# A change to a kernel

A Trainium2 kernel in raw Bass. Each change is traced through the code before it is run; then its result is given, and at the end why.

## The inputs

From the reference program:

~~~python
D_MODEL = 1024
BATCH = 1
SEQ = 128
DEPTH = 1
DEC_BATCH = 1
DEC_SEQ = 1024
PAST_LEN = 128
F32 = jnp.float32
GRID_W = 64
EPS = 1e-6
NEG = -1e30
M_HEADS = 4
M_WIDTH = D_MODEL // 2
M_DH = M_WIDTH // M_HEADS
M_CHUNK = 64
A_HEADS = 8
A_KV = 2
A_REP = A_HEADS // A_KV
A_DH = (D_MODEL // 2) // A_HEADS
WINDOW = 128
BLOCK = 128
ROPE_BASE = 10000.0
IN_SIZES = (M_WIDTH, M_WIDTH, M_WIDTH, M_WIDTH, 4 * M_HEADS, A_HEADS * A_DH, A_KV * A_DH, A_KV * A_DH)
IN_COLS = 4 * M_WIDTH + 4 * M_HEADS + (A_HEADS + 2 * A_KV) * A_DH
N_KEYS = 128
N_EXPERTS = N_KEYS * N_KEYS
P_HEADS = 8
P_DKEY = 256
P_HALF = P_DKEY // 2
P_TOPK = 16
P_TOKBLK = 128
kernel_name = 'hybrid_mlstm_swa_peer_diffusion_step'
_drawn_inputs = setup_inputs
def setup_inputs(seed: int = 0) -> dict:
    key = jax.random.key(seed)
    ks = jax.random.split(key, 28)
    def nrm(k, shape, s=1.0):
        return (s * jax.random.normal(k, shape)).astype(F32)
    gate_base = jnp.tile(jnp.repeat(jnp.array([0.0, 3.0], F32), M_HEADS), 2)
    return {
        'x_prompt': nrm(ks[0], (BATCH, SEQ, D_MODEL)),
        'x_sample': nrm(ks[1], (DEC_BATCH, DEC_SEQ, D_MODEL)),
        'c': nrm(ks[2], (DEC_BATCH, D_MODEL)),
        'cache_attn_k': nrm(ks[3], (DEC_BATCH, DEPTH, PAST_LEN, A_KV, A_DH)),
        'cache_attn_v': nrm(ks[4], (DEC_BATCH, DEPTH, PAST_LEN, A_KV, A_DH)),
        'state_mlstm_C': nrm(ks[5], (DEC_BATCH, DEPTH, 2, M_HEADS, M_DH, M_DH)),
        'state_mlstm_n': nrm(ks[6], (DEC_BATCH, DEPTH, 2, M_HEADS, M_DH)),
        'state_mlstm_m': nrm(ks[7], (DEC_BATCH, DEPTH, 2, M_HEADS)),
        'c_ctx': nrm(ks[8], (D_MODEL,)),
        'w_ada': nrm(ks[9], (DEPTH, D_MODEL, 6 * D_MODEL), D_MODEL ** -0.5),
        'b_ada': nrm(ks[10], (DEPTH, 6 * D_MODEL), 0.01),
        'norm1_g': 1.0 + nrm(ks[11], (DEPTH, D_MODEL), 0.05),
        'norm2_g': 1.0 + nrm(ks[12], (DEPTH, D_MODEL), 0.05),
        'w_in': nrm(ks[13], (DEPTH, D_MODEL, IN_COLS), D_MODEL ** -0.5),
        'b_gates': gate_base + nrm(ks[14], (DEPTH, 4 * M_HEADS), 0.5),
        'mh_norm_g': 1.0 + nrm(ks[15], (DEPTH, M_WIDTH), 0.05),
        'q_norm_g': 1.0 + nrm(ks[16], (DEPTH, A_DH), 0.05),
        'k_norm_g': 1.0 + nrm(ks[17], (DEPTH, A_DH), 0.05),
        'sink_logits': nrm(ks[18], (DEPTH, A_HEADS)),
        'w_out': nrm(ks[19], (DEPTH, D_MODEL, D_MODEL), D_MODEL ** -0.5),
        'peer_w_q': nrm(ks[20], (DEPTH, D_MODEL, P_HEADS * P_DKEY), D_MODEL ** -0.5),
        'peer_sub_a': nrm(ks[21], (DEPTH, N_KEYS, P_HALF), P_HALF ** -0.5),
        'peer_sub_b': nrm(ks[22], (DEPTH, N_KEYS, P_HALF), P_HALF ** -0.5),
        'peer_u': nrm(ks[23], (DEPTH, N_EXPERTS, D_MODEL), D_MODEL ** -0.5),
        'peer_v': nrm(ks[24], (DEPTH, N_EXPERTS, D_MODEL), P_HEADS ** -0.5),
    }
def setup_inputs(seed=0):
    import zlib
    import numpy as np
    out = dict(_drawn_inputs(seed))
    spreads = {}
    factors = {'state_mlstm_C': 5.638,
     'state_mlstm_n': 8.0,
     'state_mlstm_m': 8.0,
     'mh_norm_g': 3.198,
     'q_norm_g': 7.988,
     'sink_logits': 44.354}
    for name, (base, spread) in spreads.items():
        noise = np.random.default_rng([zlib.crc32(name.encode()), seed]).standard_normal(out[name].shape)
        drawn = base * np.exp(spread * noise) if base else spread * noise
        out[name] = __import__('jax').numpy.asarray(drawn.astype(out[name].dtype))
    for name, factor in factors.items():
        out[name] = (out[name] * factor).astype(out[name].dtype)
    return out
~~~

## The kernel

This version passes the check below. Parts that the changes do not touch are left out, as marked.

~~~python
from contextlib import ExitStack
from itertools import chain
import numpy as np
import concourse.bass as bass
from concourse import mybir
ALU = mybir.AluOpType
ACT = mybir.ActivationFunctionType
AX = mybir.AxisListType
F32 = mybir.dt.float32
U32 = mybir.dt.uint32
P = 128
D = 1024
KD = D // P
TILES = 9
COND = 2
MH, MW = 4, 512
AH, AKV, ADH = 8, 2, 64
QKH = AH + AKV
PH, TOPK = 8, 16
SLOTS = PH * TOPK
GROUP = 8
NSIDE = 2 * PH
# ... lines 23 to 29 left out
NC = 2
# ... lines 31 to 36 left out
    def __init__(self, eng, sem, per=0, t=0, tick=None):
# ... lines 38 to 55 left out
def conditioning(nc, g, io):
# ... lines 57 to 59 left out
    with ExitStack() as ctx:
        def sb(name, shape, dt=F32):
            return ctx.enter_context(nc.sbuf_tensor(name, shape, dt))
# ... lines 63 to 81 left out
        with nc.Block() as block:
            @block.sync
            def _(sp):
# ... lines 85 to 88 left out
            def _(act):
# ... lines 90 to 110 left out
            def _(pool):
# ... lines 112 to 119 left out
            def _(pe):
# ... lines 121 to 137 left out
                for i, dst in enumerate((shiftT, scaleT)):
# ... lines 139 to 144 left out
            def _(dve):
# ... lines 146 to 238 left out
def gate_columns(pe, g, dst, d, ti, ends):
    end = P - 1 if d == 0 else 0
    side = slice(32 * d, 32 * d + MH)
    for h in range(MH if ends else 0):
        pe.matmul(dst[:, P + h:P + h + 1], g.sel[side, h, :],
                  g.inter[side, ti * P + end:ti * P + end + 1], start=True, stop=True)
# ... lines 245 to 260 left out
def back_rows(dve, g, c):
# ... lines 262 to 275 left out
    for r in range(2):
        part = slice(32 * r, 32 * r + MH)
        end = P - 1 if r == 0 else 0
        last = dve.tensor_tensor(g.ends[part, r], chunks(g.inter[part, :])[:, :, end].unsqueeze(1).to_broadcast([MH, MH, TILES]),
                                 g.ident[part, part].unsqueeze(2).to_broadcast([MH, MH, TILES]), ALU.mult)
    last.then_inc(g.s_rows, 1)
def project_in(nc, g, io):
# ... lines 283 to 286 left out
    with ExitStack() as ctx:
        def sb(name, shape, dt=F32):
            return ctx.enter_context(nc.sbuf_tensor(name, shape, dt))
# ... lines 290 to 301 left out
        heads = sb("in_heads", [P, QKH * ADH + AKV * ADH + 4 * MH])
# ... lines 303 to 322 left out
        s_xr = sem("in_x_rms_ready")
# ... lines 324 to 330 left out
        s_xn = sem("in_xn_ready")
# ... lines 332 to 356 left out
        with nc.Block() as block:
            @block.sync
            def _(sp):
# ... lines 360 to 433 left out
            def _(pool):
# ... lines 435 to 437 left out
                def normalise(t):
                    pool.wait_ge(s_x, t * 16 + 16)
                    pool.wait_ge(s_xr, t)
                    pool.tensor_tensor(xn[:], xn[:], rms[:, QKH:QKH + 1].to_broadcast([P, D]), ALU.mult).then_inc(s_xn, 1)
                def swap(t):
                    pool.wait_ge(s_normed, t + 1)
                    src = heads[:, 0:QKH * ADH].rearrange("p (h s c) -> p h s c", s=2, c=ADH // 4)
# ... lines 445 to 452 left out
                for d in range(2):
                    pool.tensor_copy(g.rfix[d][:], g.rows[d][:, 0:P]).then_inc(s_xn, 1)
# ... lines 455 to 462 left out
            def _(pe):
                def turn_x(t):
                    pe.wait_ge(s_xn, t)
# ... lines 466 to 474 left out
                def tile(t, par, first=False, last=False):
                    if not first:
                        pe.wait_ge(s_hT0, t)
                        pe.wait_ge(s_hT1, t)
                    for b, (c0, n) in enumerate(((C_A, 512), (C_R, REST), (C_Q, 512), (C_K, 512), (C_V, 512), (C_O, 512))):
                        if first and b != 1:
                            i = max(b - 1, 0)
                            pe.wait_ge(g.s_w_in[i], W_IN_BASE[i] + W_IN_DONE)
                        if b >= 3 or not first:
                            if b < 2:
                                pe.wait_ge(s_za, t * 4 - 2 + b)
                            elif b == 2:
                                pe.wait_ge(s_za, t * 4)
                            elif b < 5:
# ... lines 489 to 491 left out
                        for k in range(KD):
# ... lines 493 to 495 left out
                            if last and k == EACH and b == 3:
                                pe.wait_ge(s_ae, len(PARTS))
                                pe.wait_ge(s_xn, TILES + 1)
# ... lines 499 to 511 left out
                        if b == 4:
                            if not first:
# ... lines 514 to 518 left out
                    if not first:
                        pe.wait_ge(s_aqTe, t)
                        pe.wait_ge(s_attTd, t)
                    for h in range(AH // 2):
                        pe.transpose(aqTp[:, h * P:(h + 1) * P], heads[:, h * P:(h + 1) * P], g.ident[:])
                    mm = pe.transpose(akTp[:, 0:P], heads[:, AH * ADH:QKH * ADH], g.ident[:])
# ... lines 525 to 539 left out
                for t in range(TILES):
                    tile(t, t % 2, first=t == 0, last=t == TILES - 1)
            @block.scalar
            def _(act):
# ... lines 544 to 552 left out
                def tile(t, par, first=False, last=False):
# ... lines 554 to 560 left out
                    if not first:
# ... lines 562 to 572 left out
                    elif not first:
                        gate_logs(act, g, t - 1, s_attTd)
                    if not first:
# ... lines 576 to 584 left out
                    if first:
# ... lines 586 to 613 left out
                for t in range(TILES):
                    tile(t, t % 2, first=t == 0, last=t == TILES - 1)
            @block.vector
            def _(dve):
# ... lines 618 to 629 left out
                def tile(t, par, first=False, seed=False, last=False):
# ... lines 631 to 637 left out
                    if not first:
                        dve.wait_ge(s_attT, t)
                    dve.tensor_copy(heads[:, 0:NQ].rearrange("p (r g d) -> p g r d", g=AKV, d=ADH),
                                    zp[0][:].rearrange("p (g r d) -> p g r d", g=AKV, d=ADH)).then_inc(s_zd, 1)
                    dve.wait_ge(s_z, t * 6 + 2)
                    dve.tensor_copy(heads[:, NQ:NQ + REST], zp[1][:, 0:REST]).then_inc(s_zd, 1)
# ... lines 644 to 646 left out
                    c.link(dve.tensor_tensor(sqh, heads[:, 0:NK], heads[:, 0:NK], ALU.mult))
                    hv = heads[:, 0:NK].rearrange("p (h d) -> p h d", d=ADH)
# ... lines 649 to 653 left out
                    dve.reciprocal(rms[:], rms[:]).then_inc(s_xr, 1)
                    dve.wait_ge(s_xr, t + 1)
                    c.link(dve.tensor_tensor(hv, hv, rms[:, 0:QKH].unsqueeze(2).to_broadcast([P, QKH, ADH]), ALU.mult))
                    if first:
                        dve.wait_ge(s_small, 32)
                        dve.wait_ge(s_gz, 3)
                    dve.tensor_tensor(heads[:, 0:NK], heads[:, 0:NK], g10[:], ALU.mult).then_inc(s_normed, 1)
# ... lines 661 to 666 left out
                    if first:
                        ca.link(dve.tensor_copy(g.new_kv[:], heads[:, NQ:NQ + 2 * AKV * ADH]))
# ... lines 669 to 675 left out
                    dve.tensor_tensor(heads[:, 0:NK], heads[:, 0:NK], turned[:], ALU.add).then_inc(s_rope, 1)
                    dve.wait_ge(s_rope, t + 1)
                    ins = dve.tensor_copy(g.av[:, t + 1, :], heads[:, NK:NK + AKV * ADH])
# ... lines 679 to 693 left out
                    if not first and not last:
# ... lines 695 to 702 left out
                def add_gate_bias(gv):
                    return dve.tensor_tensor(gv, heads[:, (QKH + AKV) * ADH:].rearrange("p (d s r) -> p s d r", d=2, s=2),
# ... lines 705 to 720 left out
                def ada_take(n):
# ... lines 722 to 725 left out
                    elif PARTS[n] == 4:
# ... lines 727 to 735 left out
                for t in range(TILES):
                    tile(t, t % 2, first=t == 0, seed=t == 1, last=t == TILES - 1)
def mix_and_experts(nc, g, io):
    GROUP = 8
    PAIRS = SLOTS // NC
    SUBS = 15
    UNITS = 2 * TILES
    ML = 3 * UNITS
    LEAD = 6
    FIRST = 3
    NG = NSIDE // 4
    TURN = 6
    ROWS = TURN + 11
    PART = TURN + 28
# ... lines 750 to 755 stand in the diff
    FILL = 8
    LOW = -3.0e38
    def tiles(t):
        return (t, 0 if t == 0 else TILES - t)
    def second(t):
        return TURN + 14 if t else LEAD_STEPS - 11
    def parts(t):
# ... lines 763 to 779 stand in the diff
                return half, k - at
        return None, 0
    def due(t, r):
        if t == STREAMED - 1:
            return r < WQ_AT
        return t == 0 and r < SUBS or 17 <= r < 23 or r >= 51 or r % 2
    def pace(t, r):
        if t == STREAMED - 1:
            return int(r < 17 or r >= WQ_AT - 1) + int(r >= 48 and r % 2)
        return 1 + int(t == 0 and r % 8 == 2)
    def buffer_of(m):
        if m < HQ:
            return m % 4
        if m < NSIDE:
            return (0, 1, 4, 5)[m % 4]
# ... lines 795 to 803 left out
    def kv_next(u):
        for v in range(u + 1, UNITS):
# ... lines 806 to 812 left out
    def drive(begin, pair, mixer, route, mlstm):
        cells = mlstm()
        for _ in range(LEAD):
# ... lines 816 to 822 left out
        for k in range(LEAD_STEPS):
            for _ in range(cells_beside(k)):
                next(cells, None)
            next(steps)
        for _ in cells:
            pass
        begin()
        for t in range(TILES):
            left = steps_of(t) - steps_ahead(t) + (PART if t + 1 < TILES else 0)
            for r in range(PAIRS):
                pair(t, r)
                for _ in range(min(pace(t, r), left)):
# ... lines 835 to 838 left out
            for _ in range(left):
                next(steps)
    with ExitStack() as ctx:
        def sb(name, shape, dt=F32, **kw):
            return ctx.enter_context(nc.sbuf_tensor(name, shape, dt, **kw))
# ... lines 844 to 850 left out
        ring = [sb(f"fx_ring{i}", [P, 2 * D]) for i in range(GROUP)]
        h2r1 = [sb(f"fx_h2_1_{i}", [P, D]) for i in range(NC)]
        gate2 = sb("fx_gate2", [P, D])
        h2r = [[sb(f"fx_h2_0_{i}", [P, D]) for i in range(NC)], h2r1]
# ... lines 855 to 866 left out
        x1r = sc[:, 0:NSIDE // 2, :].rearrange("p s k -> p (s k)")
# ... lines 868 to 879 left out
        top = sb("rt_top", [P, PH, TOPK])
        pos = sb("rt_pos", [P, PH, TOPK], U32)
# ... lines 882 to 885 left out
        gsum = sb("rt_gsum", [P, PH])
        gex = sb("rt_gexp", [P, PH, TOPK])
        w_out = g.w_out
        with g.early as early:
            def esb(name, shape, dt=F32):
                return early.enter_context(nc.sbuf_tensor(name, shape, dt, side="right"))
            wq = [esb(f"rt_wq{i}", [P, HALF])[:] for i in range(WQ)] + [x[:] for x in h2r[0]]
# ... lines 893 to 898 left out
            mhg = esb("at_mh_g", [P, KD // 2])
            gate1 = esb("at_gate1", [P, D])
            s = [esb(f"at_s{i}", [P, 4 * P]) for i in range(2)]
            pT = [esb(f"at_pT{i}", [P, 4 * P]) for i in range(2)]
            nmx = esb("at_negmax", [P, AH])
            rs = esb("at_sum", [P, AH])
            mx = esb("at_max", [P, AH])
            es = esb("at_sink_exp", [P, AH])
            hq = esb("at_h_square", [P, MW])
            sg = esb("at_sigmoid", [P, MW])
            hr = esb("at_hrms", [P, MH])
            mix = esb("at_mix", [P, D])
            mixT = esb("at_mixT", [P, KD, P])
            x1 = esb("at_x1", [P, D])
            xn = esb("at_xn", [P, D])
# ... lines 914 to 919 stand in the diff
        qP = [psum(f"rt_qP{i}") for i in range(2)]
        cP = psum("rt_cP", (P, 4, P))
        sT = acc[0][:].rearrange("p (h n) -> p h n", n=P)
        oE = acc[0][:].rearrange("p (h n) -> p h n", n=256)
        R = [x[:].rearrange("p (h n) -> p h n", n=256) for x in (acc[1], qP[0], qP[1])]
        misc = cP[:].rearrange("p h n -> p (h n)")
        qP0, cP0 = ST, aP[:].rearrange("p (h n) -> p h n", n=P)
        s_ldq, s_ldk = g.s_ldq, g.s_ldk
        s_r = sem("ml_rfix_ready")
        s_col = sem("ml_colT_done")
        s_cols = sem("ml_cols_ready")
        s_gk = sem("ml_gk_ready")
        s_e = sem("ml_e_ready")
        s_eb = g.s_w[0:2]
        s_em = sem("ml_e_masked")
# ... lines 935 to 945 left out
        s_so = [sem(f"ml_state_moved{d}") for d in range(2)]
        s_hst = [sem(f"ml_h_stored{d}") for d in range(2)]
# ... lines 948 to 978 left out
        s_xr = sem("rt_x1_in")
# ... lines 980 to 983 left out
        s_xn = sem("rt_xn_ready")
# ... lines 985 to 1004 left out
        s_g = [sem(f"fx_fetched{i}") for i in range(GROUP)]
        s_xi = sem("fx_x1_in")
# ... lines 1007 to 1013 left out
        s_st = sem("fx_stored")
        with nc.Block() as block:
            @block.sync
            def _(sp):
                def load_head(t):
                    if t > 1:
                        sp.wait_ge(s_sc, heads_before(t, 2))
                    elif t:
# ... lines 1022 to 1027 left out
                def load_h(t):
                    if t == 1:
                        for d in range(2):
                            sp.wait_ge(s_hst[d], 16 * (TILES - 1))
# ... lines 1032 to 1046 left out
                def mixer(t):
                    for k in range(SUBS):
# ... lines 1049 to 1052 left out
                        if k == 2 and t:
                            sp.wait_ge(s_x1o, t * 16)
                            sp.wait_ge(s_xn, 1)
                            sp.dma_start(x1[:], io.x[t]).then_inc(s_x, 16)
                        if k == 10 and t + 1 < TILES:
                            load_head(t + 1)
                        if k == 14 and t:
                            store_x1(t)
                        yield
                def store_x1(t):
                    sp.wait_ge(s_x1, t * 2 + 2)
                    sp.dma_start(g.x1_dram[t], x1[:]).then_inc(s_x1o, 16)
                def chunk(m):
                    if m < NSIDE * STREAMED:
                        if before(m) is not None:
                            sp.wait_ge(s_qd, before(m) + 1)
                        k, half = m % KD, m // KD % 2
                        i = buffer_of(m)
                        sp.dma_start(wq[i], io.w_q[k * P:(k + 1) * P, half * HALF:(half + 1) * HALF]
# ... lines 1072 to 1078 stand in the diff
                        if k == 4 and t == 0:
                            store_x1(0)
                            chunk(HQ + 2)
                            chunk(HQ + 3)
                            sp.dma_start(gate1[:], g.gate_dram[1:1 + 1, :].to_broadcast([P, D])).then_inc(s_g1, 16)
                        half, j = query_at(t, k)
                        if half is not None and j < KD:
                            m = t * NSIDE + half * KD + j
                            for later in range(m + 1, m + 7):
# ... lines 1088 to 1100 stand in the diff
                    sp.dma_start(gate2[:], g.gate_dram[COND:COND + 1, :].to_broadcast([P, D])).then_inc(s_g2, 16)
                def load_scores(u):
                    t, d = divmod(u, 2)
                    sp.wait_ge(s_qk, u - 1)
                    load_qkT(sp, g, d, tiles(t)[d])
                def load_sums(u):
                    t, d = divmod(u, 2)
                    if u >= 4:
                        sp.wait_ge(s_e, u - 3)
                    load_gate_sums(sp, g, d, tiles(t)[d])
                def load_values(u, after):
                    t, d = divmod(u, 2)
                    sp.wait_ge(s_o, after * 2 + 2)
                    sp.wait_ge(s_cd, after * 2 + 2)
                    if u == 6:
                        sp.wait_ge(s_den, after + 1)
                    load_kv(sp, g, kv_of(u), tiles(t)[d])
                def mlstm():
                    for u in range(UNITS + 1):
# ... lines 1120 to 1123 left out
                        if 0 < u < UNITS - 1:
# ... lines 1125 to 1127 left out
                                load_values(v, u - 1)
                        if u == 4:
                            load_values(6, u - 1)
                        if u == 2:
                            sp.dma_start(gate1[:], g.gate_dram[0:0 + 1, :].to_broadcast([P, D])).then_inc(s_g1, 16)
                        if u in (1, 2):
                            d = u - 1
                            end = P - 1 if d == 0 else 0
                            sp.wait_ge(s_so[d], 16)
                            sp.wait_ge(s_cn, 4 * u)
                            sp.dma_start(io.new_c[d], cs[d]).then_inc(s_so[d], 16)
                            sp.dma_start(io.new_m[d], g.mx[32 * d:32 * d + MH, end:end + 1]).then_inc(s_so[d], 16)
                        if 2 <= u < UNITS - 2:
                            load_sums(u + 2)
                        yield
# ... lines 1143 to 1149 stand in the diff
                        sp.dma_start(gate2[:], g.gate_dram[COND + 1:COND + 1 + 1, :].to_broadcast([P, D])).then_inc(s_g2, 16)
                    if t and r == 12:
                        store_y(t - 1)
# ... lines 1153 to 1158 stand in the diff
                                sp.dma_start(w_q[:, k, part], io.w_q[k * P:(k + 1) * P, part]).then_inc(s_wqr[half], 16)
                sp.wait_ge(g.s_kv_out, 16 * TILES)
                sp.wait_ge(g.s_qkT_out, 16 * TILES)
                sp.wait_ge(g.s_aqT_out, 16 * TILES)
                load_head(0)
                for d in range(2):
                    sp.dma_start(c0[d], io.c0[d]).then_inc(s_so[d], 16)
                sp.dma_start(sink[:], io.sink).then_inc(s_small, 16)
                sp.dma_start(mhg[:], io.mh_g[0:1, :].rearrange("o (k p) -> p (o k)", p=P),
                             allow_slow_non_contiguous=True).then_inc(s_small, 16)
# ... lines 1169 to 1179 stand in the diff
            @block.gpsimd
            def _(pool):
                c = Count(pool, s_pool)
                def mixer(t):
                    for k in range(SUBS):
                        if k == 4:
                            if t:
                                pool.wait_ge(s_hl, t * 32)
                                c.link(pool.tensor_tensor(hs, hs, hq[:], ALU.add))
                            else:
                                pool.wait_ge(s_hd, 2)
                                c.link(pool.tensor_tensor(hs, hd[0], hd[1], ALU.add))
                            pool.tensor_tensor(hq[:], hs, hs, ALU.mult).then_inc(s_hs, 1)
                        if k == 8:
                            pool.wait_ge(s_hr, t + 1)
# ... lines 1195 to 1199 left out
                def route(t):
                    for _ in range(steps_of(t)):
                        yield
                def fetch(f):
                    t, i = divmod(f, SLOTS)
                    for part, (first, heads) in enumerate(parts(t)):
                        if i == first * TOPK:
                            pool.wait_ge(s_route, routed(t, part))
                    j = f % GROUP
                    pool.indirect_dma_start(out=ring[j][:], out_offset=None, in_=io.uv,
                                            in_offset=bass.IndirectOffsetOnAxis(ap=eidx[t % 2][:, i:i + 1], axis=0),
                                            ).then_inc(s_g[j], 16)
                def turn_rows(u):
# ... lines 1213 to 1216 left out
                    pool.tensor_copy(g.rfix[d][:], g.rows[d][:, ti * P:ti * P + P]).then_inc(s_r, 1)
                def divided(u):
                    d = u % 2
                    if u >= 4:
                        pool.wait_ge(s_hst[d], 16 * (u // 2 - 1))
                    pool.wait_ge(s_den, u + 1)
                    pool.tensor_tensor(hd[d].rearrange("p (h n) -> p h n", h=MH), num[d][:, :, 0:P],
                                       den[d][:].unsqueeze(2).to_broadcast([P, MH, P]), ALU.mult).then_inc(s_hd, 1)
                def mlstm():
                    turn_rows(2)
                    for u in range(UNITS + 1):
                        t, d = divmod(u, 2)
                        if 2 <= u < UNITS - 1:
                            turn_rows(u + 1)
                        if 2 <= u < UNITS - 2:
                            pool.wait_ge(s_cols, u - 1)
                            i = kv_of(u)
                            pool.wait_ge(s_ldk[i], W_IN_DONE + 16 * kv_loads(u))
                            weighted_keys(pool, g, i, d).then_inc(s_gk, 1)
                        yield
                        if 2 <= u < UNITS:
                            pool.wait_ge(s_e, u - 1)
# ... lines 1239 to 1251 stand in the diff
                        if f + GROUP < TILES * SLOTS:
                            pool.wait_ge(s_acc, f + 1)
                            fetch(f + GROUP)
                pool.iota(iota[:], pattern=[[1, TOPK]], base=0, channel_multiplier=0,
                          allow_small_or_imprecise_dtypes=True).then_inc(s_const, 1)
                drive(begin, pair, mixer, route, mlstm)
            @block.tensor
            def _(pe):
                def mixer(t):
                    def score(h):
                        if h < 2:
                            pe.wait_ge(s_x1, t * 2 - 1 + h)
                        if h >= 2:
                            pe.wait_ge(s_pT, heads_before(t, 2) + (h - 1))
                        grp = h // (AH // AKV)
# ... lines 1267 to 1349 left out
                def route(t):
                    banks = (qP if t else qP0,) * 2
                    qq = banks[0]
                    def query(half, k):
                        m = t * NSIDE + half * KD + k
                        if t < STREAMED:
# ... lines 1356 to 1385 left out
                    def turn_x1():
                        pe.wait_ge(s_xn, t + 1)
# ... lines 1388 to 1418 left out
                def columns(u):
                    t, d = divmod(u, 2)
                    pe.wait_ge(s_r, u - 1)
# ... lines 1422 to 1427 left out
                def mlstm():
                    for u in range(UNITS + 1):
                        if u == UNITS:
# ... lines 1431 to 1438 left out
                        if u:
                            pe.wait_ge(s_cn, min(u, UNITS - 2) * 4)
                        if u == UNITS - 1:
                            pe.wait_ge(s_n, u * 2 - 1)
                        if t == 1:
                            pe.wait_ge(s_so[d], 16)
# ... lines 1445 to 1457 left out
                        if 1 <= u < UNITS - 1:
                            columns(u + 1)
                        yield
                        if t:
                            if u < UNITS - 2:
# ... lines 1463 to 1465 left out
                        for p in range(2):
                            if p and t:
                                pe.wait_ge(s_t, u * 2 - 2)
                            if u < UNITS - 2:
# ... lines 1470 to 1482 left out
                def begin():
                    pe.wait_ge(s_hd, UNITS)
                def pair(t, r):
                    if t and r == 0:
                        pe.wait_ge(s_gated, t * 2)
                    for cg in range(NC):
                        i = r * NC + cg
                        pe.wait_ge(s_diag, t * SLOTS + i + 1)
                        for b in range(2):
                            mm = pe.matmul(acc[b][cg * TOKS:(cg + 1) * TOKS, :], wsel[:, i % (2 * FILL), :],
                                           ring[(t * SLOTS + i) % GROUP][:, D + b * 512:D + (b + 1) * 512],
# ... lines 1494 to 1499 left out
            def _(act):
# ... lines 1501 to 1522 left out
                                               accum_out=rs[:, h:h + 1]).then_inc(s_p, 1)
                        if t and k == 7:
                            act.wait_ge(s_dif, t + 1)
                            act.activation(es[:], es[:], ACT.Exp).then_inc(s_es, 1)
                        if t and k in (2, 4, 6, 8):
                            for h in (k - 2, k - 1):
                                act.wait_ge(s_pTp, heads_before(t, 2) + (h + 1))
                                if (t - 1) * AH + h >= 2:
                                    act.wait_ge(s_pv, heads_before(t, 1) + (h - 1))
                                act.activation(pT[h % 2][:], ST[h % 2][:], ACT.Copy).then_inc(s_pT, 1)
                        if k == 10:
                            act.wait_ge(s_mT, t + 1)
                            act.activation(mixT[:, 4:8, :].rearrange("p k n -> p (k n)"), ST[1][:], ACT.Copy).then_inc(s_mTe, 1)
                        yield
                def route(t):
# ... lines 1538 to 1544 stand in the diff
                            else:
                                act.wait_ge(s_x1, 2)
                            act.activation(qs, x1t, ACT.Square, accum_out=ss[:]).then_inc(s_sq, 1)
                        if k == TURN - 2:
                            act.wait_ge(s_ms, t + 1)
                            act.activation(ss[:], ss[:], ACT.Sqrt).then_inc(s_rt, 1)
                        if k == TURN - 1:
                            act.wait_ge(s_rr, t + 1)
                            act.activation(qs, x1t, ACT.Copy, scale=ss[:]).then_inc(s_xn, 1)
                        if k == TURN:
                            act.wait_ge(s_xT, t + 1)
                            cnd = min(t, 1)
                            for j in range(4, KD):
                                last = act.activation(hq2T[:, j, :], qq[1][:, (j - 4) * P:(j - 3) * P], ACT.Identity,
                                                      bias=g.shift[:, 1, j, cnd:cnd + 1], scale=g.scale[:, 1, j, cnd:cnd + 1])
                            last.then_inc(s_hTe, 1)
                        if ROWS < k <= ROWS + NC:
                            cg = k - ROWS - 1
                            act.wait_ge(s_h2p, t * NC + cg + 1)
                            if t >= 2:
                                act.wait_ge(s_st, (t - 1) * 16)
                            act.activation(h2r[t % 2][cg][:, 512:D], qq[1][:], ACT.Copy).then_inc(s_h2a, 1)
                        half, j = query_at(t, k)
                        if half is not None and j == 8:
                            act.wait_ge(s_qd, t * NSIDE + (half + 1) * KD)
                            for b in range(2):
                                last = act.activation(qs[:, b * 512:(b + 1) * 512], banks[half][b][:], ACT.Copy)
                            last.then_inc(s_qs, 1)
                        if half is not None and j == 9:
                            act.wait_ge(s_qt, t * 2 + half + 1)
                            if t * 2 + half:
                                act.wait_ge(s_c, (t * 2 + half) * 2)
                            for b in range(2):
                                act.activation(qT[b][:].rearrange("p k n -> p (k n)"), banks[half][b][:], ACT.Copy).then_inc(s_qT, 1)
                        for hh, at in enumerate((TURN, second(t))):
                            if at + 10 <= k < at + 12:
                                b = 2 * hh + k - at - 10
# ... lines 1582 to 1588 stand in the diff
                def store_h(u):
                    t, d = divmod(u, 2)
                    if u < 2:
                        return
                    act.wait_ge(s_hd, u + 1)
                    act.dma_start(g.h_dram[d, tiles(t)[d]], hd[d]).then_inc(s_hst[d], 16)
                def exponentials(u):
                    d = u % 2
                    act.wait_ge(s_col, u - 1)
                    act.wait_ge(s_den, u - 1)
                    if u >= 4:
                        act.wait_ge(s_gk, u - 3)
                    last = gate_exponentials(act, g, misc, d, u < FIRST)
                    if u == FIRST:
                        last = act.activation(decay[:].rearrange("p r h t -> p (r h t)"),
# ... lines 1604 to 1609 left out
                def mlstm():
                    for u in range(UNITS + 1):
                        if u == UNITS:
# ... lines 1613 to 1628 left out
                        if 1 <= u < UNITS - 1:
# ... lines 1630 to 1646 left out
            def _(dve):
                ca = Count(dve, s_att)
                cr = Count(dve, s_mid)
                def mixer(t):
# ... lines 1651 to 1659 left out
                    for k in range(SUBS):
# ... lines 1661 to 1711 left out
                        if k in (12, 14):
                            half = k // 2 - 6
                            hc = slice(half * 512, (half + 1) * 512)
# ... lines 1715 to 1718 left out
                            ca.link(dve.tensor_tensor(xn[:, hc], ST[half][:], gate1[:, hc], ALU.mult))
                            dve.tensor_tensor(x1[:, hc], x1[:, hc], xn[:, hc], ALU.add).then_inc(s_x1, 1)
# ... lines 1721 to 1743 left out
                def route(t):
# ... lines 1745 to 1747 left out
                    for k in range(steps_of(t)):
# ... lines 1749 to 1760 left out
                        if ROWS < k <= ROWS + NC:
                            cg = k - ROWS - 1
                            dve.wait_ge(s_h2p, t * NC + cg + 1)
                            if t >= 2:
                                dve.wait_ge(s_st, (t - 1) * 16)
                            dve.tensor_copy(h2r[t % 2][cg][:, 0:512], qq[0][:]).then_inc(s_h2d, 1)
                        next(best, None)
                        yield
                    for _ in best:
                        yield
                def choose(t):
                    c = cr
                    at = 0
                    for i, (first, heads) in enumerate(parts(t)):
# ... lines 1775 to 1783 stand in the diff
                    part = slice(first * TOPK, (first + heads) * TOPK)
                    for b in range(first // 2, (first + heads) // 2):
                        dve.wait_ge(s_cs, t * NG + (b + 1))
                        yield from top16(c, range(4 * b, 4 * b + 4), sc, srest, val, idx)
                    v4 = val[:, lists, :].rearrange("p (h s) k -> p h s k", s=2)
                    c4 = cand[:, hs4, :].rearrange("p h (a b) -> p h a b", a=TOPK)
                    c.link(dve.tensor_tensor(c4, v4[:, :, 0, :].unsqueeze(3).to_broadcast([P, heads, TOPK, TOPK]),
                                             v4[:, :, 1, :].unsqueeze(2).to_broadcast([P, heads, TOPK, TOPK]), ALU.add))
                    yield
                    yield from top16(c, range(first, first + heads), cand, rest, top, pos)
                    dve.tensor_tensor(gex[:, hs4], top[:, hs4], top[:, hs4, 0:1].to_broadcast([P, heads, TOPK]),
                                      ALU.subtract).then_inc(s_gd, 1)
                    posf = pos[:, hs4, :].rearrange("p h k -> p (h k)")
                    c.link(dve.tensor_scalar(psel[:, 0, part], posf, 4, None, ALU.logical_shift_right))
                    c.link(dve.tensor_scalar(psel[:, 1, part], posf, TOPK - 1, None, ALU.bitwise_and))
                    c.link(dve.tensor_copy(pself[:, :, part], psel[:, :, part]))
# ... lines 1800 to 1802 left out
                    used = flat[:, 0:heads * TOPK * TOPK]
                    h3 = used.rearrange("p (q b) -> p q b", b=TOPK)
                    h4 = used.rearrange("p (h a b) -> p h a b", h=heads, b=TOPK)
                    for side in range(2):
                        c.link(dve.tensor_tensor(h3, pself[:, side, part].unsqueeze(2).to_broadcast([P, heads * TOPK, TOPK]),
                                                 iota[:].unsqueeze(1).to_broadcast([P, heads * TOPK, TOPK]), ALU.is_equal))
                        c.link(dve.tensor_tensor(h4, h4, i4[:, :, side, :].unsqueeze(2).to_broadcast([P, heads, TOPK, TOPK]),
                                                 ALU.mult))
                        c.link(dve.tensor_reduce(ab[:, side, part], h3, AX.X, ALU.add))
                        yield
                    pairs = slice(first * TOPK // NC, (first + heads) * TOPK // NC)
                    for cg in range(NC):
                        tok = slice(cg * TOKS, (cg + 1) * TOKS)
                        of = ab[tok, :, part].rearrange("p s (k n) -> p s k n", n=NC)
# ... lines 1817 to 1824 left out
                    for cg in range(NC):
                        tok = slice(cg * TOKS, (cg + 1) * TOKS)
                        of = gex[tok, hs4, :].rearrange("p h (k n) -> p h k n", n=NC)
                        for half in range(NC):
                            to = gates[t % 2][half * TOKS:(half + 1) * TOKS, :].rearrange("p (h k c) -> p h k c", h=PH, c=NC)
                            ins = dve.tensor_tensor(to[:, hs4, :, cg], of[:, :, :, half],
                                                    gsum[tok, hs4].unsqueeze(2).to_broadcast([TOKS, heads, TOPK // NC]), ALU.mult)
# ... lines 1832 to 1834 left out
                def mlstm():
                    cm = Count(dve, s_mlc)
                    for u in range(UNITS + 1):
                        if u:
                            finish(u - 1, cm)
                        if u == UNITS:
# ... lines 1841 to 1855 left out
                def finish(u, cm):
# ... lines 1857 to 1859 left out
                    if u in (2, 3):
                        dve.wait_ge(s_so[d], 48)
                    held_c = c0[d] if u in (2, 3) else cs[d]
                    for p in range(2):
                        if u < UNITS - 2:
                            dve.wait_ge(s_cd, u * 2 + (p + 1))
                        for j in range(2 if u < UNITS - 2 else 0):
# ... lines 1867 to 1878 left out
                            dve.tensor_tensor(nv, nv, (R[0], oE)[p][:, :, 0:C1], ALU.add).then_inc(s_n, 1)
                    dve.wait_ge(s_n, u * 2 + 2)
                    if u >= 2:
                        dve.wait_ge(s_hd, u - 1)
                    cm.link(dve.scalar_tensor_tensor(den[d][:], num[d][:, :, P], -1.0, num[d][:, :, P], ALU.mult, ALU.max))
                    cm.link(dve.tensor_tensor(den[d][:], den[d][:], cols[d][:, 2, :], ALU.max))
                    dve.reciprocal(den[d][:], den[d][:]).then_inc(s_den, 1)
                def begin():
                    for d in range(2):
                        dve.wait_ge(s_hst[d], 16 * (TILES - 1))
                    dve.tensor_reduce(pick[:], g.ident[:].rearrange("p (s t) -> p t s", s=NC), AX.X, ALU.add).then_inc(s_const, 1)
                    dve.wait_ge(s_const, 2)
                def close(t):
                    dve.wait_ge(s_acc, (t + 1) * SLOTS)
                    dve.wait_ge(s_g2, 16 + 16 * min(t, 1))
# ... lines 1894 to 1913 stand in the diff
                    if r == 0:
                        dve.wait_ge(s_h2a, (t + 1) * NC)
                        dve.wait_ge(s_h2d, (t + 1) * NC)
                    if (r * NC) % FILL == 0:
                        lo = (r * NC) % (2 * FILL)
                        if n * NC >= 2 * FILL:
                            dve.wait_ge(s_acc, n * NC - FILL)
                        dve.tensor_tensor(wsel[:, lo:lo + FILL, :], pick[:].unsqueeze(1).to_broadcast([P, FILL, TOKS]),
                                          gates[t % 2][:, r * NC:r * NC + FILL].unsqueeze(2).to_broadcast([P, FILL, TOKS]),
                                          ALU.mult).then_inc(s_fill, 1)
                    for cg in range(NC):
                        i = r * NC + cg
                        j = (t * SLOTS + i) % GROUP
                        col = i % (2 * FILL)
                        dve.wait_ge(s_g[j], 16 * ((t * SLOTS + i) // GROUP + 1))
                        dve.tensor_tensor_reduce(out=ring[j][:, 0:D], in0=ring[j][:, 0:D], in1=h2r[t % 2][cg][:],
# ... lines 1930 to 1938 left out
def program(nc, tensors):
    ctx = ExitStack()
    io = Names()
    io.x = tensors["x"]
    io.cond_cols = tensors["cond_cols"]
    io.w_ada = tensors["w_ada"]
    io.b_ada = tensors["b_ada"]
    io.norm_cols = tensors["norm_cols"]
    io.w_in = tensors["w_in"]
    io.b_gates = tensors["b_gates"]
    io.head_norm = tensors["head_norm"]
    io.trig = tensors["trig"]
    io.m0 = tensors["m0"]
    io.c0 = tensors["c0"]
    io.cache_kT = tensors["cache_kT"]
    io.cache_v = tensors["cache_v"]
    io.att_mask = tensors["att_mask"]
    io.sink = tensors["sink"]
    io.mh_g = tensors["mh_g"]
    io.w_out = tensors["w_out"]
    io.w_q = tensors["w_q"]
    io.subT = tensors["subT"]
    io.uv = tensors["uv"]
    io.y = tensors["y"]
    io.new_kv = tensors["new_kv"]
    io.new_c = tensors["new_c"]
    io.new_m = tensors["new_m"]
    with ctx:
        def sb(name, shape, dt=F32):
            return ctx.enter_context(nc.sbuf_tensor(name, shape, dt))
# ... lines 1969 to 1976 left out
        g.s_x = ctx.enter_context(nc.semaphore("in_x_in"))
        uses = ("gate_sums", "gate_sums", "w_in_then_w_q", "w_in_then_w_q")
        g.s_w = [ctx.enter_context(nc.semaphore(f"ada_w_then_{use}_in{j}")) for j, use in enumerate(uses)]
# ... lines 1980 to 1997 left out
        g.x1_dram = dram("x1_scratch", (TILES, P, D))
        with ExitStack() as mixers:
# ... lines 2000 to 2003 left out
            with ExitStack() as state:
# ... lines 2005 to 2015 left out
                g.w_out = g.early.enter_context(nc.sbuf_tensor("w_in_qk_then_w_out", [P, KD, D], F32, side="right"))
                with ExitStack() as weights:
                    g.w_in = weights.enter_context(nc.sbuf_tensor("w_in", [P, KD, IN_COLS - C_V], F32, side="right"))
                    g.xn = weights.enter_context(nc.sbuf_tensor("in_xn", [P, D], F32, side="right"))
                    g.hT0 = weights.enter_context(nc.sbuf_tensor("in_hT0", [P, KD, P], F32, side="right"))
                    conditioning(nc, g, io)
                    g.new_kv = weights.enter_context(nc.sbuf_tensor("new_kv", [P, 2 * AKV * ADH], F32, side="right"))
# ... lines 2023 to 2109 left out
~~~

## The check

Each version is built for the chip and then run in the instruction-level simulator with its race detector on. The run must end, and the outputs must be finite and agree with the reference within bounds. A version can fail by a data race, a semaphore race, a deadlock, NaN or inf, wrong values, a read of memory that it has not written, or a refusal by the build. The simulator fills memory that was never written with NaN and refuses most reads of bytes that still belong to an earlier tile.

## Change 1, to the kernel above

~~~diff
--- before.py
+++ after.py
@@ -750,6 +750,7 @@
     LEAD_STEPS = TURN + 24
     HQ = NSIDE // 2
     WQ_AT = 30
+    IN_GATE_ROOM = 4
     WQ = 2
     STREAMED = 3
     HALF = NSIDE // 2 * P
@@ -763,17 +764,19 @@
         return ((0, 2), (2, 2), (4, 4)) if t == 0 else ((0, 4), (4, 4))
     def routed(t, i):
         return i + 1 + (t * 2 + 1 if t else 0)
-    def pieces(heads):
-        return 9 + 2 * heads
+    def pace_of_ranking(t, i):
+        return 2 if t == 0 and i == 0 else 1
+    def pieces(t, i):
+        return -(-(9 + 2 * parts(t)[i][1]) // pace_of_ranking(t, i))
     def picks(t, i):
         if i == 0:
             return TURN + 11
-        after = picks(t, i - 1) + pieces(parts(t)[i - 1][1])
+        after = picks(t, i - 1) + pieces(t, i - 1)
         return max(after, second(t) + 11) if parts(t)[i][0] == PH // 2 else after
     def steps_ahead(t):
         return PART if t else LEAD_STEPS
     def steps_of(t):
-        return picks(t, len(parts(t)) - 1) + pieces(PH // 2)
+        return picks(t, len(parts(t)) - 1) + pieces(t, len(parts(t)) - 1)
     def query_at(t, k):
         for half, at in enumerate((TURN, second(t))):
             if at <= k < at + 11:
@@ -914,6 +917,11 @@
         wq += [mix[:], mixT[:].rearrange("p k n -> p (k n)")]
         hs = mix[:, 0:MW]
         w_q = sb("rt_w_q", [P, KD, 2 * D], side="right")
+        x1_kept = [sb(f"fx_x1_kept{i}", [P, D], side="right") for i in range(2)]
+        def kept_on_chip(t):
+            return t >= STREAMED
+        def x1_of(t):
+            return x1_kept[t % 2] if kept_on_chip(t) else h2r[t % 2][0]
         acc = [psum(f"fx_acc{i}") for i in range(2)]
         ST = [psum(f"at_sP{i}") for i in range(2)]
         aP = psum("at_aP")
@@ -1072,7 +1080,11 @@
                                      ).then_inc(s_wq[i], 16)
                 def route(t):
                     for k in range(steps_of(t)):
-                        if k == 0 and t:
+                        if k == 0 and t > STREAMED:
+                            if kept_on_chip(t - 2):
+                                sp.wait_ge(s_st, (t - 1) * 16)
+                            load_kept_x1(t)
+                        elif k == 0 and t and t < STREAMED:
                             sp.wait_ge(s_route, routed(t, 0) - 1)
                             sp.wait_ge(s_x1o, t * 16 + 16)
                             sp.dma_start(x1r, g.x1_dram[t]).then_inc(s_xr, 16)
@@ -1088,13 +1100,15 @@
                                 if before(later) == m:
                                     chunk(later)
                         yield
+                def load_kept_x1(t):
+                    sp.dma_start(x1_of(t)[:], g.x1_dram[t]).then_inc(s_xr, 16)
                 def load_x1(t):
                     sp.wait_ge(s_dot, (t + 1) * SLOTS)
                     sp.wait_ge(s_x1o, t * 16 + 16)
-                    sp.dma_start(h2r[t % 2][0][:], g.x1_dram[t]).then_inc(s_xi, 16)
+                    sp.dma_start(x1_of(t)[:], g.x1_dram[t]).then_inc(s_xi, 16)
                 def store_y(t):
                     sp.wait_ge(s_out, t + 1)
-                    sp.dma_start(io.y[t], h2r[t % 2][0][:]).then_inc(s_st, 16)
+                    sp.dma_start(io.y[t], x1_of(t)[:]).then_inc(s_st, 16)
                 def begin():
                     for d in range(2):
                         sp.wait_ge(s_hst[d], 16 * (TILES - 1))
@@ -1143,7 +1157,7 @@
                         yield
                         yield
                 def pair(t, r):
-                    if t and r == 2:
+                    if t and r == 2 and not kept_on_chip(t - 1):
                         load_x1(t - 1)
                     if t == 1 and r == 4:
                         sp.wait_ge(s_gated, 2)
@@ -1153,6 +1167,7 @@
                     if t == STREAMED - 1 and r == WQ_AT:
                         sp.wait_ge(s_qd, NSIDE * STREAMED)
                         sp.wait_ge(s_x1o, TILES * 16)
+                        load_kept_x1(STREAMED)
                         for half in range(2):
                             part = slice(half * HALF, (half + 1) * HALF)
                             for k in range(KD):
@@ -1169,11 +1184,10 @@
                 load_h(0)
                 sp.dma_start(x1[:], io.x[0]).then_inc(s_x, 16)
                 drive(begin, pair, mixer, route, mlstm)
-                load_x1(TILES - 1)
                 for b in range(2):
                     hc = slice(b * 512, (b + 1) * 512)
                     sp.wait_ge(s_out, TILES + b)
-                    sp.dma_start(io.y[TILES - 1][:, hc], h2r[(TILES - 1) % 2][0][:, hc]).then_inc(s_st, 16)
+                    sp.dma_start(io.y[TILES - 1][:, hc], x1_of(TILES - 1)[:, hc]).then_inc(s_st, 16)
                 for d in range(2):
                     sp.wait_ge(s_so[d], 48)
                 sp.wait_ge(s_st, TILES * 16 + 16)
@@ -1239,13 +1253,19 @@
                             causal(pool, g, d).then_inc(s_em, 1)
                         if u:
                             divided(u - 1)
-                        yield
-                        yield
+                        if u == UNITS - 1:
+                            fetch_in_gate_room()
+                        yield
+                        yield
+                def fetch_in_gate_room():
+                    pool.wait_ge(s_r, UNITS - 2)
+                    for d in range(2):
+                        pool.wait_ge(s_so[d], 48)
+                    for f in range(IN_GATE_ROOM):
+                        fetch(f)
                 def begin():
                     pool.wait_ge(s_hd, UNITS)
-                    for d in range(2):
-                        pool.wait_ge(s_hst[d], 16 * (TILES - 1))
-                    for f in range(GROUP):
+                    for f in range(IN_GATE_ROOM, GROUP):
                         fetch(f)
                 def pair(t, r):
                     for f in range((t * PAIRS + r) * NC, (t * PAIRS + r + 1) * NC):
@@ -1538,7 +1558,7 @@
                     banks = (qP if t else qP0,) * 2
                     qq = banks[0]
                     for k in range(steps_of(t)):
-                        x1t = x1r if t else x1[:]
+                        x1t = x1_of(t)[:] if kept_on_chip(t) else x1r if t else x1[:]
                         if k == TURN - 3:
                             if t:
                                 act.wait_ge(s_xr, t * 16)
@@ -1582,7 +1602,7 @@
                                 act.wait_ge(s_c, t * NG + (b + 1))
                                 act.activation(sc[:, 4 * b:4 * b + 4, :], cP[:] if t else cP0, ACT.Copy).then_inc(s_cs, 1)
                         for i, (first, heads) in enumerate(parts(t)):
-                            if k == picks(t, i) + pieces(heads) - 3:
+                            if k == picks(t, i) + pieces(t, i) - (2 if pace_of_ranking(t, i) == 2 else 3):
                                 act.wait_ge(s_gd, routed(t, i))
                                 act.activation(gex[:, first:first + heads], gex[:, first:first + heads], ACT.Exp).then_inc(s_ge, 1)
                         yield
@@ -1775,9 +1795,10 @@
                         while at < picks(t, i):
                             at += 1
                             yield
-                        for _ in chosen(c, t, i, first, heads):
-                            at += 1
-                            yield
+                        for piece, _ in enumerate(chosen(c, t, i, first, heads), 1):
+                            if piece % pace_of_ranking(t, i) == 0 or piece == 9 + 2 * heads:
+                                at += 1
+                                yield
                 def chosen(c, t, i, first, heads):
                     hs4 = slice(first, first + heads)
                     lists = slice(2 * first, 2 * (first + heads))
@@ -1894,20 +1915,26 @@
                     for b in range(2):
                         hc = slice(b * 512, (b + 1) * 512)
                         dve.tensor_tensor(h2r[t % 2][1][:, hc], acc[b][:], gate2[:, hc], ALU.mult).then_inc(s_gated, 1)
+                def x1_loaded(t):
+                    if kept_on_chip(t):
+                        dve.wait_ge(s_xr, t * 16)
+                        dve.wait_ge(s_xn, t + 1)
+                    else:
+                        dve.wait_ge(s_xi, t * 16 + 16)
                 def add_x1(t):
                     dve.wait_ge(s_gated, t * 2 + 2)
-                    dve.wait_ge(s_xi, t * 16 + 16)
-                    xo = h2r[t % 2][0]
+                    x1_loaded(t)
+                    xo = x1_of(t)
                     dve.tensor_tensor(xo[:], xo[:], h2r[t % 2][1][:], ALU.add).then_inc(s_out, 1)
                     dve.wait_ge(s_out, t + 1)
                 def finish_tile(t):
-                    xo, part = h2r[t % 2]
+                    xo, part = x1_of(t), h2r[t % 2][1]
                     for b in range(2):
                         hc = slice(b * 512, (b + 1) * 512)
                         dve.wait_ge(s_acc, (t + 1) * SLOTS + b)
                         dve.tensor_tensor(part[:, hc], acc[b][:], gate2[:, hc], ALU.mult).then_inc(s_gated, 1)
                         dve.wait_ge(s_gated, t * 2 + 1 + b)
-                        dve.wait_ge(s_xi, t * 16 + 16)
+                        x1_loaded(t)
                         dve.tensor_tensor(xo[:, hc], xo[:, hc], part[:, hc], ALU.add).then_inc(s_out, 1)
                 def pair(t, r):
                     n = t * PAIRS + r
~~~

### Trace

1. Hunks in order.
 - Constants: `IN_GATE_ROOM = 4`.
 - Routing: `pieces(t, i)` replaces `pieces(heads)`. Tile 0's part 0 ranks at pace 2, so `picks`, `steps_of` and `left` move.
 - Buffers: two `x1_kept` tiles [128, 1024] F32 on the right side; `x1_of(t)` selects one of them for t >= 3.
 - SP route: tiles 4..8 load x1 into `x1_kept` on `s_xr`; tiles 1 and 2 still load `x1r`; tile 3 loads in `pair(2, 30)`.
 - SP load/store: `load_x1` only for tiles 0..2; `store_y` and the final stores use `x1_of`; the last `load_x1` is gone.
 - Pool: fetches 0..3 move into the mLSTM cell u = 17, behind `s_r` and `s_so`. `begin` loses its `s_hst` waits and fetches 4..7.
 - ACT: `x1t` source and the step of the Exp.
 - DVE: paced `choose`; `x1_loaded` waits `s_xr` and `s_xn`.

2. Paced ranking, tile 0. Part 0 has heads = 2, so 9 + 4 = 13 pieces. `choose` yields after pieces 2, 4, ..., 12 and, by `piece == 9 + 2 * heads`, after 13, which is 7 yields. `pieces(0, 0)` = ceil(13/2) = 7. Thus picks are 17, 24 and max(24 + 13, 19 + 11) = 37, and `steps_of(0)` = 54. For t > 0: picks 17 and max(34, 31) = 34, total 51, unchanged.

3. Can the Exp on ACT and the ranking on DVE wait on each other? Formerly ACT issued it beside piece 11 (step picks + 10). Now it is step 17 + 7 - 2 = 22. DVE step 17 runs pieces 1-2, and step 22 runs 11-12. ACT's other work at k = 22 is empty: `query_at` gives half 1, j = 3, the score copies are at 16, 17, 29, 30, and the h2 copies at 18, 19. The Exp still lines up with piece 11, and the other parts keep `- 3`. Inputs: part 0 needs `s_cs` 1, from ACT step 16; part 1 needs 2, from step 17, and starts at 24; part 2 needs copies made at 29 and 30, and starts at 37. No inversion.

4. Does the shorter route 0 start route 1 too soon? `left` = 54 - 30 + 34 = 58. With `pace(0, r)`, 24 steps are used after r = 20, so route 1 begins at r = 21. Its SP step waits `s_route` 3 and `s_x1o` 32; both are semaphore waits on true producers, and `due(0, r)` is true for r < 15, the mixer's 15 substeps. Fetch i = 32 is issued at f = 24 (r = 12), while part 1 ends at step 36, near r = 5. Fetch i = 64 is at r = 28, while part 2 ends at r = 20. Earlier than before, with no new block.

5. Space and aliasing of `x1_kept`. They are allocated after `with g.early` closes, behind `w_q` (64 KiB), reaching 72 KiB. Early holds `w_out` 32, two `rt_wq` 8, `gate1` 4, `s` 4, `pT` 4, `hq` and `sg` 4, `mix` 4, `mixT` 4, `x1` 4, `xn` 4: 72 KiB, plus small tiles and the tiles in lines left out. Growth therefore stays within the earlier right-side peak. The new tiles may lie over `x1` and `xn`, which `w_q` perhaps did not reach. `load_kept_x1(3)` follows `sp.wait_ge(s_qd, NSIDE * STREAMED)` and `sp.wait_ge(s_x1o, TILES * 16)`. The second means every x1 store landed; those follow `s_x1`, which follows the DVE reads of `xn` and the projected output. Streamed weights in `mix` and `mixT` are covered by `s_qd`. Tile 4's load comes later on the same SP queue, so the waits cover it.

6. `s_xr` values. Loads for tiles 1, 2, 3, 4, ..., 8 give 16 t each; ACT waits `t * 16`. Tile 3: route 2 ends after 17 steps (r = 0..16), route 3 step 0 falls at r = 29, the SP load is in `pair(2, 30)`, and ACT needs it at step 3, r = 32. No cycle. Could load 4's increments meet the wait for 48? The Trainium skill warns that two DMAs in flight on one semaphore can fill each other's count. Load 4 is issued in tile 3 at r = 17, after `store_y(2)` at r = 12, which waits `s_out` 3. DVE posts that in tile 3, behind route 3's normalisation, which needed ACT's `s_xr` 48. So load 3 has landed. Load 5 waits `s_st` 64, hence `s_out` 4, hence tile 4's normalisation.

7. Reuse of `x1_kept`. Tile 5 overwrites slot 1 after `s_st` >= (5 - 1) * 16 = 64, stores 0..3. `store_y(3)` is issued at `pair(4, 12)`, and route 5 step 0 is at r = 17; `store_y(4)` is not yet issued. ACT's reads of tile 3 finished, since `x1_loaded` waits `s_xn` 4 before the in-place add. Tile 8 waits `s_st` 112, stores 0..6: the same pattern. At the end `s_xr` is 128 and `s_xn` 9 for `finish_tile(8)`, and `s_st` ends at 8 * 16 + 32 = 160, matching the wait.

8. What went with the removed `s_route` wait for t >= 3? It also ordered ACT's rewriting of `sc` and `qs` after the previous tile's ranking. For `sc`: ACT itself waits `s_gd` at `routed(t, 1)` in the last part, which DVE posts after `top16` has read `sc`. For `qs`: within one tile ACT already writes it at k = 28 (second(t) = 20, j = 8) while part 0 ranks over steps 17 to 33, with no printed wait there other than `s_qd`, so part 0's ranking likely does not use it, and the same `s_gd` wait covers the previous tile's. ACT also waits `s_ms` from DVE, behind the whole previous route, but only after its Square into `qs` at k = 3. `x1r` has no printed reader for t >= 3.

9. h2r. ACT and DVE still wait `s_st` (t - 1) * 16 before writing `h2r[t % 2]`. The store of tile t - 2 follows its add, which follows the dots and the gated product. Still covered. `s_xi` now serves tiles 0..2, values 16..48.

10. Early fetch at pool u = 17. `s_r` totals `turn_rows(2)` plus 3..17, 16 = `UNITS - 2`. `s_so[d]`: 16 for `c0`, then 32, making 48, so `cs` and `g.mx` have been stored. Last reader of `rfix`: `columns(17)` on PE; ACT's exponentials wait `s_col` 16, and Pool waits `s_e` 16 just before, at u = 17. Gate rows are then idle, if rings 0..3 lie over them; the placement lines are left out.

11. Could the fetch deadlock? It waits `s_route` 1, posted about DVE step 23. After it Pool owes only `divided(17)` at u = 18. `store_h(17)` on ACT needs that; if ACT met it before step 22, a cycle would close. ML = 3 * UNITS counts the cells before u = 18, and `for _ in cells: pass` would drain any tail after the 30 lead steps. `cells_beside` is left out, but the printed shape likely places u = 18 late in the lead steps, after step 22. DVE's `finish(17)` needs only `s_hd` 16, posted before the fetch. No cycle in the printed lines.

12. The dropped `s_hst` waits. Rings 4..7 are now written after `s_hd` 18 while ACT's last h stores may still read `hd`. Does `hd` lie in a ring? Its definition is left out. SP `begin` still waits `s_hst` before loading `gate2`, and DVE `begin` before `pick`. `hd` is 2 * 512 floats, the size of `gate2`. No printed line places it in a ring, so the race is possible but not shown.

13. Weighing. The riskiest new access with printed lines is the DMA into `x1_kept[1]` over early memory, closed by `sp.wait_ge(s_x1o, TILES * 16)`; its reuse is closed by `s_st`. The open points are the placement of `hd` and the cell schedule, both unseen. The forecast is a pass, with a race on the ring memory as the next most likely result.

Verdict before the run: it passes the check (chance of passing: 71 in 100).

### Result

The version passed the check.

## Why change 1 passed

A near version failed with a data race:

~~~text
RaceCondition: Single-core race (core 0)
WRITE(fx_x1_kept1) without proper synchronization with prior op WRITE(at_x1) that updates in_x_in to 288, but this WRITE only waited on in_x_in >= 272. Both are SDMA packets (numbered per (queue, engine) ring, over the whole run, in the order their producers registered them): prior is packets on HWDGE queue of SP (qSPDynamicHW) engines 0,1,2,3,4,5,6,7,8,9,10,11,12,13,14,15 (#295 on engine 0); current is packets on HWDGE queue of SP (qSPDynamicHW) engines 0,1,2,3,4,5,6,7,8,9,10,11,12,13,14,15 (#296 on engine 0): same ring (engine 0), but no packet from #295 up to (not including) #296 carries DM [cut]
[cut]
~~~

From that version to this one:

~~~diff
--- before.py
+++ after.py
@@ -1081,9 +1081,9 @@
                 def route(t):
                     for k in range(steps_of(t)):
-                        if k == 0 and t and kept_on_chip(t):
+                        if k == 0 and t > STREAMED:
                             if kept_on_chip(t - 2):
                                 sp.wait_ge(s_st, (t - 1) * 16)
-                            sp.dma_start(x1_of(t)[:], g.x1_dram[t]).then_inc(s_xr, 16)
-                        elif k == 0 and t:
+                            load_kept_x1(t)
+                        elif k == 0 and t and t < STREAMED:
                             sp.wait_ge(s_route, routed(t, 0) - 1)
                             sp.wait_ge(s_x1o, t * 16 + 16)
@@ -1101,4 +1101,6 @@
                                     chunk(later)
                         yield
+                def load_kept_x1(t):
+                    sp.dma_start(x1_of(t)[:], g.x1_dram[t]).then_inc(s_xr, 16)
                 def load_x1(t):
                     sp.wait_ge(s_dot, (t + 1) * SLOTS)
@@ -1166,4 +1168,5 @@
                         sp.wait_ge(s_qd, NSIDE * STREAMED)
                         sp.wait_ge(s_x1o, TILES * 16)
+                        load_kept_x1(STREAMED)
                         for half in range(2):
                             part = slice(half * HALF, (half + 1) * HALF)
~~~

The easiest place to break is the first load into `x1_kept[1]`, whose bytes can lie over mixer tiles such as `at_x1`. The near version issued tile 3's load at step 0 of `route(3)`, in its branch for `k == 0 and t and kept_on_chip(t)`, with no wait in that branch, since `kept_on_chip(1)` is false. The message names the pair: the write of `fx_x1_kept1` against the write of `at_x1` that brings `in_x_in` to 288, with only 272 waited on. 288 is 18 times 16, the last x load if tiles 0 to 8 were loaded in both phases.

Route 3 step 0 falls at `pair(2, 29)` by the printed pacing, one pair before the waits at `r == WQ_AT`. This version moves the load to `load_kept_x1(STREAMED)` behind `sp.wait_ge(s_x1o, TILES * 16)`. The full count means that all nine x1 stores have landed; each waits `s_x1`, which follows the DVE add that reads the loaded `x1`. So the last load, its readers and the store are finished. Loads 4 to 8 follow on the same SP queue, after that wait.

The rule is from the code and the message: a write to new memory over a dead tile must be ordered after that tile's last access. The DMA page agrees that sharing a ring does not order a later DMA's write after an earlier DMA's write.

On a chip. No chip run of this version is shown, and a pass in the simulator leaves that open.

The trace in hindsight. The forecast was right. Step 5 decided it, with `sp.wait_ge(s_x1o, TILES * 16)`; step 6 placed route 3 step 0 at r = 29, just before that wait. Step 4's "24 steps are used after r = 20, so route 1 begins at r = 21" holds: the pace is 1 plus one extra at r = 2, 10 and 18, which is 24 steps after r = 20. Its "i = 32 is issued at f = 24" holds too: f + 8 = 32 gives r = 12. Steps 10, 11 and 12 rested on left-out lines: ring placement, `cells_beside`, and where `hd` lies. The pass settles these for the simulator only.

To carry over. When a DMA fills a new buffer that may overlie an earlier phase's tiles, check that its issue point comes after waits, a drain or a barrier covering the last access to those tiles, not merely after earlier DMAs on the same queue; of those DMAs' accesses, only a read in the same ring, that is one queue of one DMA engine, needs none of these.
